# A change to a kernel

A Trainium2 kernel in Tile for eight cores. Each change is traced through the code before it is run; then its result is given, and at the end why.

## The inputs

From the reference program:

~~~python
D_MODEL = 1024
BATCH = 1
SEQ = 2048
DEPTH = 1
N_ATTN_HEADS = 4
ATTN_HEAD_DIM = 64
ATTN_V_DIM = 2 * ATTN_HEAD_DIM
ATTN_WIDTH = N_ATTN_HEADS * ATTN_V_DIM
LRU_WIDTH = D_MODEL - ATTN_WIDTH
LRU_BLOCKS = 8
LRU_BLOCK_DIM = LRU_WIDTH // LRU_BLOCKS
LRU_CONV_WIDTH = 4
LRU_CONV_LEFT = 2
LRU_C = 8.0
N_DIRECTIONS = 2
IN_WIDTH = 3 * ATTN_WIDTH + 2 * LRU_WIDTH
D_FF = 2816
FFN_CONV_WIDTH = 3
FFN_CONV_LEFT = (FFN_CONV_WIDTH - 1) // 2
Q_BLOCK = 128
NORM_EPS = 1e-6
kernel_name = "hymba_diffattn_rglru_convglu_encoder"
_drawn_inputs = setup_float32
def setup_float32(seed: int = 0) -> dict:
    key = jax.random.key(0)
    ks = jax.random.split(key, 24)
    f32 = jnp.float32
    def nrm(k, shape, scale):
        return jax.random.normal(k, shape, f32) * scale
    a0 = jax.random.uniform(ks[12], (DEPTH, N_DIRECTIONS, LRU_WIDTH), f32, 0.9, 0.999)
    s0 = a0 ** (1.0 / LRU_C)
    lru_lambda = jnp.log(s0) - jnp.log1p(-s0)
    return {
        "x": jax.random.normal(ks[0], (BATCH, SEQ, D_MODEL), f32),
        "attn_norm_g": 1.0 + nrm(ks[1], (DEPTH, D_MODEL), 0.02),
        "w_in": nrm(ks[2], (DEPTH, D_MODEL, IN_WIDTH), D_MODEL ** -0.5),
        "lambda_q1": nrm(ks[3], (DEPTH, ATTN_HEAD_DIM), 0.1),
        "lambda_k1": nrm(ks[4], (DEPTH, ATTN_HEAD_DIM), 0.1),
        "lambda_q2": nrm(ks[5], (DEPTH, ATTN_HEAD_DIM), 0.1),
        "lambda_k2": nrm(ks[6], (DEPTH, ATTN_HEAD_DIM), 0.1),
        "subln_g": 1.0 + nrm(ks[7], (DEPTH, ATTN_V_DIM), 0.02),
        "lru_conv_w": nrm(ks[8], (DEPTH, LRU_CONV_WIDTH, LRU_WIDTH), LRU_CONV_WIDTH ** -0.5),
        "lru_conv_b": nrm(ks[9], (DEPTH, LRU_WIDTH), 0.02),
        "lru_w_a": nrm(ks[10], (DEPTH, N_DIRECTIONS, LRU_BLOCKS, LRU_BLOCK_DIM, LRU_BLOCK_DIM), LRU_BLOCK_DIM ** -0.5),
        "lru_b_a": nrm(ks[11], (DEPTH, N_DIRECTIONS, LRU_WIDTH), 0.1),
        "lru_w_x": nrm(ks[13], (DEPTH, N_DIRECTIONS, LRU_BLOCKS, LRU_BLOCK_DIM, LRU_BLOCK_DIM), LRU_BLOCK_DIM ** -0.5),
        "lru_b_x": nrm(ks[14], (DEPTH, N_DIRECTIONS, LRU_WIDTH), 0.1),
        "lru_lambda": lru_lambda,
        "w_out": nrm(ks[15], (DEPTH, D_MODEL, D_MODEL), D_MODEL ** -0.5),
        "ffn_norm_g": 1.0 + nrm(ks[16], (DEPTH, D_MODEL), 0.02),
        "w_up": nrm(ks[17], (DEPTH, D_MODEL, 2 * D_FF), D_MODEL ** -0.5),
        "ffn_conv_w": nrm(ks[18], (DEPTH, FFN_CONV_WIDTH, 2 * D_FF), FFN_CONV_WIDTH ** -0.5),
        "ffn_conv_b": nrm(ks[19], (DEPTH, 2 * D_FF), 0.02),
        "w_down": nrm(ks[20], (DEPTH, D_FF, D_MODEL), D_FF ** -0.5),
        "final_norm_g": 1.0 + nrm(ks[21], (D_MODEL,), 0.02),
    }
def setup_float32(seed=0):
    import zlib
    import numpy as np
    out = dict(_drawn_inputs(seed))
    spreads = {}
    factors = {'lambda_q1': 3.932,
     'lambda_k1': 2.854,
     'lambda_q2': 8.0,
     'subln_g': 5.196,
     'lru_b_a': 5.804,
     'lru_b_x': 4.545,
     'ffn_norm_g': 4.282,
     'ffn_conv_b': 4.373,
     'final_norm_g': 2.746}
    for name, (base, spread) in spreads.items():
        noise = np.random.default_rng([zlib.crc32(name.encode()), seed]).standard_normal(out[name].shape)
        drawn = base * np.exp(spread * noise) if base else spread * noise
        out[name] = __import__('jax').numpy.asarray(drawn.astype(out[name].dtype))
    for name, factor in factors.items():
        out[name] = (out[name] * factor).astype(out[name].dtype)
    return out
def setup_inputs():
    return {k: jnp.asarray(v).astype(jnp.bfloat16) for k, v in setup_float32(0).items()}
~~~

## The kernel

This version passes the check below.

~~~python
import numpy as np
import ml_dtypes
import concourse.bass as bass
import concourse.tile as tile
from concourse.kernels.custom_comms.operand import get_peer_info
from concourse.libnrt import ArmIdentity
from concourse import mybir
BF = mybir.dt.bfloat16
F32 = mybir.dt.float32
AF = mybir.ActivationFunctionType
ALU = mybir.AluOpType
AX = mybir.AxisListType
GROUPS = [list(range(8))]
EPS = 1e-6
D = 1024
S = 2048
DFF = 2816
KB = 1024
def input_shard_spec():
    ch = ("core_a", "core_b", "hbm")
    return {
        "x": (None, ch, None),
        "lru_conv_w": (None, None, ch),
        "lru_conv_b": (None, ch),
        "lru_w_a": (None, None, ch, None, None),
        "lru_b_a": (None, None, ch),
        "lru_w_x": (None, None, ch, None, None),
        "lru_b_x": (None, None, ch),
        "lru_lambda": (None, None, ch),
    }
def _tables():
    bf = ml_dtypes.bfloat16
    t = np.arange(S)
    hi, lo = (t // 128) * 128.0, (t % 128) * 1.0
    one, zero = np.ones(S), np.zeros(S)
    aug = np.zeros((8, 3, 5, S), np.float32)
    corr = np.zeros((8, 128, 128), np.float32)
    sc = np.zeros((8, 4), np.float32)
    j = np.arange(128)[:, None]
    i = np.arange(128)[None, :]
    for r in range(8):
        c = 8.0 * 2.0 ** (-2 * (r // 2 + 1))
        aug[r, 0] = np.stack([-c * hi, -c * lo, one, one, zero])
        aug[r, 1] = -aug[r, 0]
        aug[r, 1, 2:4] = -1.0
        aug[r, 2] = np.stack([one, one, c * hi, c * lo, one])
        corr[r] = -2.0 * c * np.maximum(j - i, 0)
        sc[r] = [1.0 - r % 2, -(r % 2), 0.0 if r == 0 else 1.0, 0.0 if r == 7 else 1.0]
    return aug.astype(bf), corr.astype(bf), sc
def kernel(tc, ins, outs):
    nc = tc.nc
    with tc.tile_pool(name="sb", bufs=1) as sb, tc.tile_pool(
        name="ps", bufs=1, space=bass.MemoryType.PSUM
    ) as ps:
        ET = mybir.EngineType
        with tc.manual_schedule(engines={ET.PE, ET.Activation, ET.DVE, ET.Pool, ET.SP}):
            _body(tc, nc, ins, outs, sb, ps)
def _body(tc, nc, ins, outs, sb, ps):
    pe, act, dve, pool, sp = nc.tensor, nc.scalar, nc.vector, nc.gpsimd, nc.sync
    cnt = [0]
    def T(shape, dt, off, name):
        cnt[0] += 1
        n = f"{name}_{cnt[0]}"
        return sb.tile(shape, dt, offset=off, name=n, tag=n)
    def P(shape, bank, name, dt=F32):
        cnt[0] += 1
        n = f"{name}_{cnt[0]}"
        return ps.tile(shape, dt, offset=bank * 2048, name=n, tag=n)
    cur = [0]
    def C(shape, dt, name):
        size = int(np.prod(shape[1:])) * (2 if dt == BF else 4)
        size = (size + 31) // 32 * 32
        t = T(shape, dt, cur[0], name)
        cur[0] += size
        return t
    pid = nc.partition_id()
    aug_np, corr_np, sc_np = _tables()
    id_d = nc.inline_tensor(np.eye(128).astype(ml_dtypes.bfloat16), name="id_tab")
    aug_d = nc.inline_tensor(aug_np, name="aug_tab")
    sc_d = nc.inline_tensor(sc_np, name="sc_tab")
    ct_d = nc.inline_tensor(corr_np, name="corr_tab")
    halo_d = nc.dram_tensor("halo_rows", [8, 2, D], BF)
    ident_t = C([128, 128], BF, "ident")
    corr_t = C([128, 128], BF, "corr")
    ident, corr = ident_t[:], corr_t[:]
    ident2t = C([128, 64], BF, "ident2t")
    eps = C([128, 2], F32, "eps")
    sct = C([128, 4], F32, "sct")
    gatt = C([128, 8], BF, "gatt")
    gatt32 = C([128, 8], F32, "gatt32")
    gffn = C([128, 8], BF, "gffn")
    gffn32 = C([128, 8], F32, "gffn32")
    gsub = C([128, 1], BF, "gsub")
    gsub32 = C([128, 1], F32, "gsub32")
    gfin = C([128, D], BF, "gfin")
    cwr = C([44, 4, 128], BF, "cwr")
    cw32 = C([128, 4, 44], F32, "cw32")
    lpar = C([128, 8], BF, "lpar")
    lpar32 = C([128, 8], F32, "lpar32")
    kk = C([128, 6], F32, "kk")
    wga = C([128, 2, 64], BF, "wga")
    wgx = C([128, 2, 64], BF, "wgx")
    dg = C([128, 4, 128], BF, "dg")
    lq = C([128, 4, 64], BF, "lq")
    lp = C([128, 2, 64], F32, "lp")
    ls = C([128, 4], F32, "ls")
    fac = C([128, 1], F32, "fac")
    ssq = C([128, 4], F32, "ssq")
    mhalf = C([128, 4], F32, "mhalf")
    half = C([128, 1], F32, "half")
    rs = C([128, 16], F32, "rs")
    rso = C([128, 8], F32, "rso")
    fss = C([128, 8], F32, "fss")
    hcol = C([128, 8, 2], BF, "hcol")
    O_WOUT = 9 * KB
    assert cur[0] <= O_WOUT, cur[0]
    O_WUP = O_WOUT + 16 * KB
    O_WDN = O_WUP + 88 * KB
    O_R = O_WDN + 44 * KB
    cur[0] = O_R
    rQ = C([128, 8, 512], BF, "rQ")
    QR = C([128, 8, 256], BF, "QR")
    V = C([128, 16, 129], BF, "V")
    O_PT = cur[0]
    cur[0] += 6 * KB
    oS = [C([128, 8, 128], BF, "oS") for _ in range(2)]
    cS = [C([128, 8, 128], BF, "cS") for _ in range(2)]
    yr = C([128, 4, 256], BF, "yr")
    O_YSD = cur[0]
    ysd = C([64, 8, 256], BF, "ysd")
    xm = C([128, 2, D], BF, "xm")
    O_X2 = cur[0]
    x2 = C([128, 2, D], F32, "x2")
    O_TMP = cur[0]
    rG = T([64, 8, 256], BF, O_X2, "rG")
    win = T([128, 8, 2560], BF, O_WUP, "win")
    o = O_WUP + 44 * KB
    hT = T([128, 8, 256], BF, o, "hT")
    xs = T([128, 2, D], BF, o + 4 * KB, "xs")
    junk = T([128, 2, D], BF, o + 8 * KB, "junk")
    sV = T([128, 8, 2, 129], BF, o + 12 * KB, "sV")
    o = O_WUP + 66 * KB
    sX = T([64, 8, 256], BF, o, "sX")
    sG = T([64, 8, 256], BF, o + 4 * KB, "sG")
    sQ = T([64, 8, 512], BF, o + 8 * KB, "sQ")
    x = ins["x"]
    w_in = ins["w_in"]
    act.dma_start(out=lpar[:, 7:8], in_=ins["lru_lambda"].rearrange("o d c -> (d c) o"))
    act.dma_start(out=ident, in_=id_d[:, :])
    for t in range(2):
        sp.dma_start(out=xm[:, t, :], in_=x[0, t * 128 : (t + 1) * 128, :])
    sp.dma_start(out=gatt[:], in_=ins["attn_norm_g"][0, :].rearrange("(k p) -> p k", p=128))
    def load_win(c0, n):
        sp.dma_start(
            out=win[:, :, c0 : c0 + n], in_=w_in[0, :, c0 : c0 + n].rearrange("(k p) c -> p k c", p=128)
        )
    for c0 in (1536, 1792, 2048, 2304):
        load_win(c0, 256)
    for c0 in (0, 512):
        load_win(c0, 256)
    for i, nm in enumerate(("lambda_q1", "lambda_k1", "lambda_q2", "lambda_k2")):
        sp.dma_start(out=lq[:, i, :], in_=ins[nm][:, :].to_broadcast([128, 64]))
    pool.dma_start(out=lpar[0:64, 0:4], in_=ins["lru_conv_w"][0].rearrange("t c -> c t"))
    for d in range(2):
        pool.dma_start(out=lpar[64 * d : 64 * d + 64, 4:5], in_=ins["lru_conv_b"].rearrange("o c -> c o"))
    pool.dma_start(out=lpar[:, 5:6], in_=ins["lru_b_a"].rearrange("o d c -> (d c) o"))
    pool.dma_start(out=lpar[:, 6:7], in_=ins["lru_b_x"].rearrange("o d c -> (d c) o"))
    pool.dma_start(out=wga[0:64], in_=ins["lru_w_a"][0, :, 0].rearrange("d i j -> i d j"))
    pool.dma_start(out=wgx[0:64], in_=ins["lru_w_x"][0, :, 0].rearrange("d i j -> i d j"))
    warm = T([128, 512], BF, O_PT, "warm")
    dve.memset(warm[:], 0.0)
    dve.memset(eps[:, 0:1], EPS)
    dve.memset(mhalf[:], -0.5)
    dve.memset(half[:], 0.5)
    xr = T([128, S + 4], BF, O_WDN, "xr")
    dve.memset(xr[64:128, :], 0.0)
    pw = P([128, 512], 7, "pwarm")
    def warmup(n):
        for _ in range(n):
            pe.matmul(pw[:], warm[:, 0:128], warm[:], start=True, stop=True)
    warmup(16)
    def rstd(ap, eps=EPS):
        if eps:
            pool.tensor_scalar(ap, ap, eps, None, ALU.add)
        pool.tensor_tensor(ap, ap, mhalf[:, 0 : ap.shape[1]], ALU.pow)
    act.activation(junk[:, 0, :], xm[:, 0, :], AF.Square, scale=D**-0.5, accum_out=ssq[:, 0:1])
    dve.tensor_tensor_reduce(
        junk[:, 1, :], xm[:, 1, :], xm[:, 1, :], 1.0 / D, EPS, ALU.mult, ALU.add, ssq[:, 1:2]
    )
    dve.tensor_copy(gatt32[:], gatt[:])
    dve.tensor_copy(kk[:, 0:1], lpar[:, 7:8])
    act.activation(kk[:, 1:2], kk[:, 0:1], AF.Abs)
    act.activation(kk[:, 1:2], kk[:, 1:2], AF.Exp, scale=-1.0)
    act.activation(kk[:, 1:2], kk[:, 1:2], AF.Ln, bias=1.0)
    rstd(ssq[:, 0:1])
    rstd(ssq[:, 1:2], 0.0)
    for t in range(2):
        dve.tensor_scalar(xs[:, t, :], xm[:, t, :], ssq[:, t : t + 1], None, ALU.mult)
    for t in range(2):
        tp = [P([128, 4, 128], 2 * t + e, "tp", BF) for e in range(2)]
        for e in range(2):
            for k in range(4):
                pe.transpose(tp[e][:, k, :], xs[:, t, (4 * e + k) * 128 : (4 * e + k + 1) * 128], ident)
        for k in range(4):
            for e in range(2):
                dst, g = hT[:, 4 * e + k, t * 128 : (t + 1) * 128], gatt32[:, 4 * e + k : 4 * e + k + 1]
                if e:
                    act.activation(dst, tp[e][:, k, :], AF.Copy, scale=g)
                else:
                    dve.tensor_scalar(dst, tp[e][:, k, :], g, None, ALU.mult)
    warmup(6)
    for t_ in (wga, wgx, dg):
        dve.memset(t_[64:128], 0.0)
    dve.memset(xr[0:64, 0:2], 0.0)
    dve.memset(xr[0:64, S + 2 : S + 4], 0.0)
    dve.memset(sV[:, :, :, 128:129], 1.0)
    dve.tensor_scalar(kk[:, 2:3], kk[:, 0:1], -1.0, 0.0, ALU.mult, ALU.max)
    dve.tensor_tensor(kk[:, 3:4], kk[:, 1:2], kk[:, 2:3], ALU.add)
    dve.tensor_scalar(kk[:, 4:5], kk[:, 3:4], -4.0, None, ALU.mult)
    dve.tensor_scalar(kk[:, 5:6], kk[:, 3:4], 4.0, None, ALU.mult)
    kneg, kpos = kk[:, 4:5], kk[:, 5:6]
    nbk = [0]
    def proj(c0, name):
        nbk[0] += 1
        pg = P([128, 256], 4 + nbk[0] % 4, name)
        for k in range(8):
            pe.matmul(pg[:], win[:, k, c0 : c0 + 128], hT[:, k, :], start=k == 0, stop=k == 7)
        return pg
    def proj_qk(m):
        pg = proj(128 * m, "pq")
        for e in range(2):
            dve.tensor_copy(sQ[:, 2 * m + e, 0:256], pg[64 * e : 64 * e + 64, :])
        pg = proj(512 + 128 * m, "pk")
        for e in range(2):
            act.copy(sQ[:, 2 * m + e, 256:512], pg[64 * e : 64 * e + 64, :])
    def proj_v(t):
        nbk[0] += 1
        pv = P([128, 4, 128], 6 + t, "pv")
        for k in range(8):
            pe.matmul(
                pv[:], hT[:, k, t * 128 : (t + 1) * 128], win[:, k, 1024:1536], start=k == 0, stop=k == 7
            )
        for c in range(2):
            dve.tensor_copy(sV[:, c::2, t, 0:128], pv[:])
    def alltoall(dst, src, pattern="R p S c -> S p R c", **kw):
        with tc.collective(replica_groups=GROUPS, shared_outs=[dst], sems=1) as cc:
            (recv,) = cc.sems
            cc.remote_dma_broadcast_einops(dst, src, remote_sem=recv, rearrange=pattern, **kw)
            cc.wait_inc(recv, 16, acquire=[dst])
    xcb = T([128, S], BF, O_WDN + 5 * KB, "xcb")
    th_r = T([128, S], F32, O_WDN + 9 * KB, "th_r")
    th_i = T([128, S], BF, O_WDN + 17 * KB, "th_i")
    aa = T([128, S], F32, O_WDN + 21 * KB, "aa")
    tau = T([128, S], BF, O_WDN + 29 * KB, "tau")
    uu = T([128, S], BF, O_WDN + 33 * KB, "uu")
    hh = T([128, S], BF, O_WDN + 9 * KB, "hh")
    def conv(c):
        px = P([128, 512], c, "px")
        for t in range(4):
            pe.matmul(px[:], dg[:, t, :], xr[:, c * 512 + t : c * 512 + t + 512], start=t == 0, stop=t == 3)
        dve.tensor_scalar(xcb[:, c * 512 : c * 512 + 512], px[:], lpar32[:, 4:5], None, ALU.add)
    def gates(c):
        cs = slice(c * 512, (c + 1) * 512)
        for w, i, dst in ((wga, 5, th_r), (wgx, 6, th_i)):
            pr = P([128, 512], i - 3, "pr")
            pe.matmul(pr[:], w[:].rearrange("i d j -> i (d j)"), xcb[:, cs], start=True, stop=True)
            act.activation(dst[:, cs], pr[:], AF.Tanh, bias=lpar32[:, i : i + 1], scale=0.5)
        act.activation(aa[:, cs], th_r[:, cs], AF.Exp, bias=kneg, scale=kneg)
        act.activation(tau[:, cs], th_r[:, cs], AF.Tanh, bias=kpos, scale=kpos)
        dve.scalar_tensor_tensor(th_i[:, cs], th_i[:, cs], 1.0, xcb[:, cs], ALU.add, ALU.mult)
        dve.scalar_tensor_tensor(uu[:, cs], aa[:, cs], 0.25, aa[:, cs], ALU.mult, ALU.mult)
        dve.scalar_tensor_tensor(tau[:, cs], uu[:, cs], 0.25, tau[:, cs], ALU.add, ALU.mult)
    def lru_sqrt(c):
        cs = slice(c * 512, (c + 1) * 512)
        act.activation(tau[:, cs], tau[:, cs], AF.Sqrt)
    def lru_u(c):
        cs = slice(c * 512, (c + 1) * 512)
        dve.tensor_tensor(uu[:, cs], tau[:, cs], th_i[:, cs], ALU.mult)
    for m in range(4):
        pg = proj(1536 + 128 * m, "pxr")
        dve.tensor_copy(sX[:, 2 * m, :], pg[0:64, :])
        act.copy(sX[:, 2 * m + 1, :], pg[64:128, :])
    alltoall(xr[0:64, 2 : S + 2].rearrange("p (R c) -> p R c", R=8), sX[:])
    for c0 in (256, 768):
        pool.tensor_copy(win[0:1, 0, c0 : c0 + 1], xr[0:1, 2:3])
        load_win(c0, 256)
    for m in range(4):
        pg = proj(2048 + 128 * m, "pgr")
        for e in range(2):
            act.activation(sG[:, 2 * m + e, :], pg[64 * e : 64 * e + 64, :], AF.Gelu_apprx_tanh)
        if m == 1:
            dve.tensor_copy(lpar32[:, 4:8], lpar[:, 4:8])
            dve.tensor_copy(lpar32[0:64, 0:4], lpar[0:64, 0:4])
            dve.tensor_scalar(lpar32[:, 5:7], lpar32[:, 5:7], 0.5, None, ALU.mult)
            for h in range(2):
                hs = slice(64 * h, 64 * h + 64)
                dve.tensor_copy(ident2t[hs, :], ident[hs, hs])
                for t in range(4):
                    dve.tensor_scalar(
                        dg[0:64, t, hs], ident[0:64, 0:64], lpar32[0:64, t : t + 1], None, ALU.mult
                    )
    alltoall(rG[:], sG[:])
    for c0 in (1024, 1280):
        pool.tensor_copy(win[0:1, 0, c0 : c0 + 1], rG[0:1, 0, 0:1])
        load_win(c0, 256)
    pool.memset(rQ[64:128], 0.0)
    pool.memset(QR[64:128], 0.0)
    pool.dma_start(out=corr, in_=ct_d[bass.ds(pid, 1), :, :].rearrange("o p f -> p (o f)"))
    pool.dma_start(out=sct[:], in_=sc_d[bass.ds(pid, 1), :].to_broadcast([128, 4]))
    for t_, i in ((rQ[64:69, :, 0:256], 0), (QR[64:69, :, :], 1), (rQ[64:69, :, 256:512], 2)):
        pool.dma_start(
            out=t_, in_=aug_d[bass.ds(pid, 1), i, :, :].rearrange("o r (R t) -> (o r) R t", R=8)
        )
    conv(0)
    conv(1)
    proj_qk(0)
    gates(0)
    conv(2)
    conv(3)
    proj_qk(1)
    gates(1)
    proj_qk(2)
    gates(2)
    proj_qk(3)
    alltoall(rQ[0:64], sQ[:])
    gates(3)
    dve.tensor_tensor(lp[:], lq[:, 0:4:2, :], lq[:, 1:4:2, :], ALU.mult)
    dve.tensor_reduce(ls[:, 0:2], lp[:], AX.X, ALU.add)
    act.activation(ls[:, 2:4], ls[:, 0:2], AF.Exp)
    for c in range(4):
        lru_sqrt(c)
    proj_v(0)
    dve.tensor_copy(QR[0:64, :, :], rQ[0:64, :, 0:256])
    proj_v(1)
    alltoall(V[:].rearrange("p (R t) c -> p R (t c)", R=8), sV[:].rearrange("p S t c -> p S (t c)"))
    for c in range(4):
        lru_u(c)
    dve.tensor_tensor(ls[:, 0:1], ls[:, 2:3], ls[:, 3:4], ALU.subtract)
    dve.tensor_scalar(ls[:, 1:2], ls[:, 0:1], 0.2, None, ALU.add)
    dve.scalar_tensor_tensor(fac[:], ls[:, 1:2], sct[:, 1:2], sct[:, 0:1], ALU.mult, ALU.add)
    sp.dma_start(out=gffn[:], in_=ins["ffn_norm_g"][0, :].rearrange("(k p) -> p k", p=128))
    sp.dma_start(out=gsub[:], in_=ins["subln_g"].rearrange("o p -> p o"))
    for t in range(3):
        sp.dma_start(out=cwr[:, t, :], in_=ins["ffn_conv_w"][0, t, :].rearrange("(k p) -> k p", p=128))
    sp.dma_start(out=cwr[:, 3, :], in_=ins["ffn_conv_b"][0, :].rearrange("(k p) -> k p", p=128))
    sp.dma_start(out=gfin[:], in_=ins["final_norm_g"].rearrange("(o n) -> o n", o=1).to_broadcast([128, D]))
    wout = T([128, 8, D], BF, O_WOUT, "wout")
    w_out = ins["w_out"]
    pool.tensor_copy(wout[0:1, 0, 0:1], V[0:1, 0, 0:1])
    for f in range(4):
        sp.dma_start(out=wout[:, f, :], in_=w_out[0, 128 * f : 128 * f + 128, :])
    for r in range(8):
        sp.dma_start(
            out=wout[16 * r : 16 * r + 16, 4:8, :],
            in_=w_out[0, 512 + 64 * r : 576 + 64 * r, :].rearrange("(f p) n -> p f n", p=16),
        )
    wup = [T([128, 2, 2 * DFF], BF, O_WUP + 22 * KB * q, "wup") for q in range(4)]
    wdn = [T([128, D], BF, O_WDN + 2 * KB * f, "wdn") for f in range(22)]
    def load_wup(i, after):
        k, h = i // 2, i % 2
        dst = wup[k // 2][:, k % 2, h * DFF : (h + 1) * DFF]
        pool.tensor_copy(dst[0:1, 0:1], after)
        sp.dma_start(out=dst, in_=ins["w_up"][0, k * 128 : k * 128 + 128, h * DFF : (h + 1) * DFF])
    def load_wdn(f, after):
        dst = wdn[f][:]
        pool.tensor_copy(dst[0:1, 0:1], after)
        sp.dma_start(out=dst, in_=ins["w_down"][0, f * 128 : f * 128 + 128, :])
    steps = [(par, hf, jp) for par in range(2) for hf in range(2) for jp in range(8)]
    pts, pos = {}, {}
    def scores(g):
        par, hf, jp = steps[g]
        blocks = [par + 2 * (4 * hf + b) for b in range(4)]
        ts = slice(par * 128, par * 128 + 128)
        qv = [rQ[:, 4 * hf : 4 * hf + 4, ts], QR[:, 4 * hf : 4 * hf + 4, ts]]
        s = P([128, 2, 512], 4 * (1 - g % 2), "s")
        for jj in range(2):
            j = 2 * jp + jj
            kt = rQ[:, jp, 256 + jj * 128 : 384 + jj * 128]
            nr = sum(1 for b in blocks if b < j)
            dia = j in blocks
            if nr:
                pe.matmul(
                    s[:, jj, 0 : nr * 128], kt, qv[1][:, 0:nr, :], start=True, stop=True, skip_group_check=True
                )
            if nr < 4:
                pe.matmul(
                    s[:, jj, nr * 128 : 512], kt, qv[0][:, nr:4, :], start=True, stop=not dia,
                    skip_group_check=True,
                )
            if dia:
                pe.matmul(
                    s[:, jj, nr * 128 : nr * 128 + 128], ident, corr, start=False, stop=True,
                    skip_group_check=True,
                )
        pt = T([128, 2, 512], BF, O_PT + 2 * KB * (g % 3), "pt")
        act.activation(pt[:], s[:], AF.Exp, scale=0.125)
        pts[g] = pt
    def pv(g):
        par, hf, jp = steps[g]
        if jp == 0:
            pos[g // 8] = [P([128, 2, 129], 6 + b, "po") for b in range(2)]
        po = pos[g // 8]
        for b2 in range(2):
            for jj in range(2):
                j = 2 * jp + jj
                for e in range(2):
                    b = 2 * b2 + e
                    pe.matmul(
                        po[b2][:, e, :], pts[g][:, jj, b * 128 : (b + 1) * 128], V[:, j, :],
                        start=j == 0 and e == 0, stop=j == 15, skip_group_check=True,
                    )
        if jp == 7:
            g0 = (g // 8) * 4
            for b in range(2):
                r2 = rs[:, g0 + 2 * b : g0 + 2 * b + 2]
                dve.reciprocal(r2, po[b][:, :, 128:129])
                dve.tensor_scalar(r2, r2, fac[:, 0:1], None, ALU.mult)
                for e in range(2):
                    c = 2 * b + e
                    dve.tensor_scalar(
                        oS[par][:, 4 * hf + c, :], po[b][:, e, 0:128], rs[:, g0 + c : g0 + c + 1], None, ALU.mult
                    )
    def attn(g0, g1, fill):
        for g in range(g0, g1):
            if g + 1 < 32:
                scores(g + 1)
            if g % 2 == 0:
                load_wup(g // 2, pts[g][0:1, 0, 0:1])
            pv(g)
            for fn in fill.get(g, ()):
                fn()
    def lru_scan():
        dve.tensor_tensor_scan(hh[0:64, :], aa[0:64, :], uu[0:64, :], 0.0, ALU.mult, ALU.add)
        dve.tensor_tensor_scan(
            hh[64:128, ::-1], aa[64:128, ::-1], uu[64:128, ::-1], 0.0, ALU.mult, ALU.add
        )
    def lru_out(c):
        py = P([64, 2, 256], 2 + c % 2, "py")
        pe.matmul(py[:], ident2t[:], hh[:, c * 512 : (c + 1) * 512], start=True, stop=True)
        dve.tensor_tensor(
            ysd[:, 2 * c : 2 * c + 2, :], py[:], rG[:, 2 * c : 2 * c + 2, :], ALU.mult
        )
    def lru_send():
        alltoall(yr[:], ysd[:], "R (f p) S c -> S (R p) f c", sizes=dict(f=4))
    hf1 = T([128, 8, 128], BF, O_TMP, "hf1")
    hf2 = T([128, 8, 134], BF, O_YSD, "hf2")
    class Mix:
        def __init__(self, t):
            ob = O_WDN + 22 * KB + 7 * KB * t
            self.t = t
            self.od = T([128, 4, 128], BF, ob, "od")
            self.osq = T([128, 4, 128], BF, ob + KB, "osq")
            self.onT = T([128, 4, 128], BF, ob + 2 * KB, "onT")
            self.hs = T([128, D], BF, ob + 3 * KB, "hs")
            self.xq = T([128, D], BF, ob + 5 * KB, "xq")
        def a(self):
            t, od = self.t, self.od
            dve.tensor_tensor(od[:], cS[t][:, 0:8:2, :], cS[t][:, 1:8:2, :], ALU.add)
            self.ro = rso[:, 4 * t : 4 * t + 4]
            for h in range(4):
                if t == 0:
                    dve.tensor_tensor_reduce(
                        self.osq[:, h, :], od[:, h, :], od[:, h, :], 1.0 / 128, EPS, ALU.mult, ALU.add,
                        self.ro[:, h : h + 1],
                    )
                else:
                    act.activation(
                        self.osq[:, h, :], od[:, h, :], AF.Square, scale=128**-0.5, accum_out=self.ro[:, h : h + 1]
                    )
            rstd(self.ro, EPS * t)
        def b(self):
            od = self.od
            for h in range(4):
                dve.tensor_scalar(od[:, h, :], od[:, h, :], self.ro[:, h : h + 1], None, ALU.mult)
        def b2(self):
            od = self.od
            tq = P([128, 4, 128], 2, "tq", BF)
            for h in range(4):
                pe.transpose(tq[:, h, :], od[:, h, :], ident)
            if self.t == 0:
                dve.tensor_scalar(self.onT[:], tq[:], gsub32[:, 0:1], None, ALU.mult)
            else:
                act.activation(self.onT[:], tq[:], AF.Copy, scale=gsub32[:, 0:1])
        def c(self, i):
            t = self.t
            if i == 0:
                self.px2 = [P([128, 512], 2 + h, "px2") for h in range(2)]
            ts = slice(t * 128, (t + 1) * 128)
            h = i // 2
            for f in range(4 * (i % 2), 4 * (i % 2) + 4):
                lhs = yr[:, f, ts] if f < 4 else self.onT[:, f - 4, :]
                pe.matmul(
                    self.px2[h][:], lhs, wout[:, (f + 4) % 8, h * 512 : (h + 1) * 512], start=f == 0, stop=f == 7
                )
            if i % 2:
                hsl = slice(h * 512, (h + 1) * 512)
                dve.tensor_tensor(x2[:, t, hsl], self.px2[h][:], xm[:, t, hsl], ALU.add)
        def d(self):
            t = self.t
            self.ss = fss[:, t : t + 1]
            if t == 0:
                dve.tensor_tensor_reduce(
                    self.xq[:], x2[:, t, :], x2[:, t, :], 1.0 / D, EPS, ALU.mult, ALU.add, self.ss
                )
            else:
                act.activation(self.xq[:], x2[:, t, :], AF.Square, scale=D**-0.5, accum_out=self.ss)
            rstd(self.ss, EPS * t)
        def e(self):
            t, hs = self.t, self.hs
            if t == 0:
                dve.tensor_scalar(hs[:], x2[:, t, :], self.ss, None, ALU.mult)
            else:
                act.activation(hs[:], x2[:, t, :], AF.Copy, scale=self.ss)
        def f(self):
            tp = P([128, 8, 128], 2, "tpn", BF)
            for k in range(8):
                pe.transpose(tp[:, k, :], self.hs[:, k * 128 : (k + 1) * 128], ident)
            for k in range(8):
                g = gffn32[:, k : k + 1]
                if self.t == 0:
                    dve.tensor_scalar(hf1[:, k, :], tp[:, k, :], g, None, ALU.mult)
                elif k % 2:
                    dve.tensor_scalar(hf2[:, k, 5:133], tp[:, k, :], g, None, ALU.mult)
                else:
                    act.activation(hf2[:, k, 5:133], tp[:, k, :], AF.Copy, scale=g)
    def ffn_params():
        pc = P([128, 4, 44], 3, "pc", BF)
        for i in range(4):
            pe.transpose(pc[:, i, :], cwr[:, i, :], ident[0:44, 0:44])
        dve.tensor_copy(cw32[:], pc[:])
        dve.tensor_copy(gffn32[:], gffn[:])
        dve.tensor_scalar(gsub32[:], gsub[:], 0.8, None, ALU.mult)
    scores(0)
    fill = {0: [lru_scan], 8: [lambda: lru_out(0), lambda: lru_out(1)], 9: [lambda: lru_out(2), lambda: lru_out(3)],
            10: [lru_send], 12: [ffn_params]}
    attn(0, 16, fill)
    alltoall(cS[0][:], oS[0][:])
    m0, m1 = Mix(0), Mix(1)
    attn(16, 32, {18: [m0.a], 19: [m0.b], 20: [m0.b2], 22: [lambda: m0.c(0)], 23: [lambda: m0.c(1)], 24: [lambda: m0.c(2)],
                  25: [lambda: m0.c(3)], 26: [m0.d], 28: [m0.e], 29: [m0.f]})
    alltoall(cS[1][:], oS[1][:])
    gt1 = T([128, 22, 128], BF, O_R, "gt1")
    gt2 = T([128, 22, 132], BF, O_R + 6 * KB, "gt2")
    nfb = [0]
    def up(hsrc, n, gt, g0, fill):
        m = n - 2
        prev = None
        def finish(f, ac, gl):
            act.activation(gl[:, 0:m], ac[:, 0, 0:m], AF.Gelu_apprx_tanh)
            pool.tensor_tensor(gt[:, f, g0 : g0 + m], gl[:, 0:m], ac[:, 1, 0:m], ALU.mult)
        for f in range(22):
            nfb[0] += 1
            i = nfb[0]
            pu = P([128, 2, n], (0, 1, 4, 5)[i % 4], "pu")
            ac = T([128, 2, 132], F32, O_R + 12 * KB + 1056 * (i % 6), "ac")
            gl = T([128, 132], BF, O_R + 12 * KB + 6336 + 288 * (i % 6), "gl")
            fis = (f, f + 22)
            for half, fi in enumerate(fis):
                for k in range(8):
                    pe.matmul(
                        pu[:, half, :], wup[k // 2][:, k % 2, fi * 128 : (fi + 1) * 128], hsrc[:, k, :],
                        start=k == 0, stop=k == 7,
                    )
            for half, fi in enumerate(fis):
                act.activation(
                    ac[:, half, 0:m], pu[:, half, 1 : m + 1], AF.Identity,
                    bias=cw32[:, 3, fi : fi + 1], scale=cw32[:, 1, fi : fi + 1],
                )
            for tap in (0, 2):
                for half, fi in enumerate(fis):
                    dve.scalar_tensor_tensor(
                        ac[:, half, 0:m], pu[:, half, tap : tap + m], cw32[:, tap, fi : fi + 1], ac[:, half, 0:m],
                        ALU.mult, ALU.add,
                    )
            if prev:
                finish(*prev)
            prev = (f, ac, gl)
            for fn in fill.get(f, ()):
                fn()
        finish(*prev)
    def halo():
        with tc.collective(replica_groups=GROUPS, shared_outs=[halo_d[:, :, :]], sems=2) as cc:
            for i, src in enumerate((m0.hs[0:1, :], m1.hs[127:128, :])):
                cc.remote_dma_broadcast_einops(
                    halo_d[:, i, :], src, remote_sem=cc.sems[i], repeat="R p c -> S (R p) c"
                )
                cc.wait_inc(cc.sems[i], 16, acquire=[halo_d[:, i, :]])
        with nc.allow_non_contiguous_dma(reason="halo"):
            for i, off in ((0, 7), (1, 1)):
                sp.dma_start(
                    out=hcol[:, :, i],
                    in_=halo_d[bass.ds((pid + off) % 8, 1), 1 - i, :].rearrange("o (k p) -> p (o k)", p=128),
                )
    def halo_in():
        for i, col in ((0, 0), (1, 133)):
            dve.scalar_tensor_tensor(
                hf2[:, :, col], hcol[:, :, i], sct[:, 2 + i : 3 + i], gffn32[:], ALU.mult, ALU.mult
            )
        dve.tensor_copy(hf2[:, :, 1:3], hf1[:, :, 0:2])
        dve.tensor_copy(hf2[:, :, 3:5], hf1[:, :, 126:128])
    def wd(f0, f1):
        def run():
            for f in range(f0, f1):
                load_wdn(f, hf2[0:1, 0, 133:134] if f >= 11 else cS[1][0:1, 0, 0:1])
        return run
    up(hf1, 128, gt1, 1, {2: [m1.a], 4: [m1.b], 6: [m1.b2, wd(0, 3)], 7: [lambda: m1.c(0), wd(3, 6)], 8: [lambda: m1.c(1)],
                          9: [lambda: m1.c(2)], 10: [lambda: m1.c(3)], 11: [m1.d, wd(6, 11)], 13: [m1.e, halo], 15: [m1.f],
                          20: [halo_in, wd(11, 22)]})
    up(hf2, 134, gt2, 0, {})
    pool.tensor_copy(gt1[:, :, 0:128:127], gt2[:, :, 0:4:3])
    by_logical = {}
    for k in range(128):
        a = ArmIdentity(k, n=128)
        by_logical[a.logical] = a.pa
    def route(logical):
        info = get_peer_info(by_logical[logical], by_logical[logical - logical % 8])
        return info.peer_pid, info.peer_routing_id, info.peer_dma_mask
    ev = [T([128, 8, D], BF, O_WUP + 20 * KB + 16 * KB * t, "ev") for t in range(2)]
    with tc.collective(replica_groups=GROUPS, shared_outs=[ev[0][:], ev[1][:]], sems=2) as cc:
        cc.wait_entry_barrier(synchronizes=[])
        for t in (1, 0):
            gsrc = gt2[:, :, 4:132] if t else gt1
            pd = [P([128, 512], (6 if t else 2) + h, "pd") for h in range(2)]
            xo = T([128, D], F32, O_WUP + 4 * KB * t, "xo")
            jk = T([128, D], BF, O_WUP + 8 * KB + 2 * KB * t, "jk")
            fin = T([128, D], BF, O_WUP + 12 * KB + 2 * KB * t, "fin")
            xg = T([128, D], F32, O_WUP + 52 * KB + 4 * KB * t, "xg")
            fs = fss[:, 2 + 3 * t : 5 + 3 * t]
            for h in range(2):
                hsl = slice(h * 512, (h + 1) * 512)
                for f in range(22):
                    pe.matmul(
                        pd[h][:], gsrc[:, f, :], wdn[f][:, hsl], start=f == 0, stop=f == 21
                    )
                dve.tensor_tensor(xo[:, hsl], pd[h][:], x2[:, t, hsl], ALU.add)
                act.activation(jk[:, hsl], xo[:, hsl], AF.Square, scale=D**-0.5, accum_out=fs[:, h : h + 1])
                if h == 0:
                    pool.tensor_scalar(fs[:, 2:3], fs[:, 0:1], EPS, None, ALU.add)
                dve.tensor_tensor(xg[:, hsl], xo[:, hsl], gfin[:, hsl], ALU.mult)
            pool.tensor_tensor(fs[:, 2:3], fs[:, 2:3], fs[:, 1:2], ALU.add)
            rstd(fs[:, 2:3], 0.0)
            act.activation(fin[:, 512:D], xg[:, 512:D], AF.Copy, scale=fs[:, 2:3])
            dve.tensor_scalar(fin[:, 0:512], xg[:, 0:512], fs[:, 2:3], None, ALU.mult)
            rows = outs[0][0].rearrange("(r t p) n -> t p r n", r=8, t=2)[t]
            for arm in tc.SwitchCoreId([mybir.EngineType.Pool, mybir.EngineType.SP], n=128):
                r = arm.logical % 8
                if r:
                    to, chip, mask = route(arm.logical)
                    cc.remote_dma(
                        ev[t][:, r, :], fin[:], remote_sem=cc.sems[t], pid=to, routing_id=chip, dma_engine_mask=mask
                    )
                else:
                    sp.dma_start(out=rows[:, 0, :], in_=fin[:])
                    got = sum(route(arm.logical + q)[2].bit_count() for q in range(1, 8))
                    cc.wait_inc(cc.sems[t], got, acquire=[ev[t][:, 1:8, :]])
                    sp.dma_start(out=rows[:, 1:8, :], in_=ev[t][:, 1:8, :])
~~~

## The check

Each version is built for the chip and then run in the instruction-level simulator with its race detector on. The run must end, and the outputs must be finite and agree with the reference within bounds. A version can fail by a data race, a semaphore race, a deadlock, NaN or inf, wrong values, a read of memory that it has not written, or a refusal by the build. The simulator fills memory that was never written with NaN and refuses most reads of bytes that still belong to an earlier tile. Tile gives a tile its slot at its first write; tiles of one tag take their slots in the order in which the code first writes them, while other ready work may be reordered; a deadlock over slots is found when the kernel is built.

## Change 1, to the kernel above

~~~diff
--- before.py
+++ after.py
@@ -111,6 +111,14 @@
     rs = C([128, 16], F32, "rs")
     rso = C([128, 8], F32, "rso")
     fss = C([128, 8], F32, "fss")
+    ones2 = C([128, 2], BF, "ones2")
+    nmx = C([128, 2], BF, "nmx")
+    gd = C([1, 4], F32, "gd")
+    flag = C([1, 1], mybir.dt.int32, "flag")
+    mx = C([128, 16, 4], F32, "mx")
+    mxb = C([128, 16], F32, "mxb")
+    nmax = C([128, 16], BF, "nmax")
+    nmaxT = C([16, 128], BF, "nmaxT")
     hcol = C([128, 8, 2], BF, "hcol")
     O_WOUT = 9 * KB
     assert cur[0] <= O_WOUT, cur[0]
@@ -124,6 +132,7 @@
     O_PT = cur[0]
     cur[0] += 6 * KB
     oS = [C([128, 8, 128], BF, "oS") for _ in range(2)]
+    O_CS = cur[0]
     cS = [C([128, 8, 128], BF, "cS") for _ in range(2)]
     yr = C([128, 4, 256], BF, "yr")
     O_YSD = cur[0]
@@ -174,6 +183,9 @@
     dve.memset(half[:], 0.5)
     xr = T([128, S + 4], BF, O_WDN, "xr")
     dve.memset(xr[64:128, :], 0.0)
+    dve.memset(ones2[:], 0.0)
+    dve.memset(ones2[0:64, 0:1], 1.0)
+    dve.memset(ones2[64:128, 1:2], 1.0)
     pw = P([128, 512], 7, "pwarm")
     def warmup(n):
         for _ in range(n):
@@ -333,6 +345,10 @@
     dve.tensor_copy(QR[0:64, :, :], rQ[0:64, :, 0:256])
     proj_v(1)
     alltoall(V[:].rearrange("p (R t) c -> p R (t c)", R=8), sV[:].rearrange("p S t c -> p S (t c)"))
+    sq = T([128, 4, 512], BF, O_CS, "sq")
+    for h in range(2):
+        qk = rQ[0:64, 4 * h : 4 * h + 4, :]
+        dve.tensor_tensor(sq[64 * h : 64 * h + 64], qk, qk, ALU.mult)
     for c in range(4):
         lru_u(c)
     dve.tensor_tensor(ls[:, 0:1], ls[:, 2:3], ls[:, 3:4], ALU.subtract)
@@ -367,7 +383,7 @@
         sp.dma_start(out=dst, in_=ins["w_down"][0, f * 128 : f * 128 + 128, :])
     steps = [(par, hf, jp) for par in range(2) for hf in range(2) for jp in range(8)]
     pts, pos = {}, {}
-    def scores(g):
+    def scores(g, again=False):
         par, hf, jp = steps[g]
         blocks = [par + 2 * (4 * hf + b) for b in range(4)]
         ts = slice(par * 128, par * 128 + 128)
@@ -392,12 +408,12 @@
                     s[:, jj, nr * 128 : nr * 128 + 128], ident, corr, start=False, stop=True,
                     skip_group_check=True,
                 )
-        pt = T([128, 2, 512], BF, O_PT + 2 * KB * (g % 3), "pt")
+        pt = pts[g] if again else T([128, 2, 512], BF, O_PT + 2 * KB * (g % 3), "pt")
         act.activation(pt[:], s[:], AF.Exp, scale=0.125)
         pts[g] = pt
     def pv(g):
         par, hf, jp = steps[g]
-        if jp == 0:
+        if jp == 0 and g // 8 not in pos:
             pos[g // 8] = [P([128, 2, 129], 6 + b, "po") for b in range(2)]
         po = pos[g // 8]
         for b2 in range(2):
@@ -424,6 +440,8 @@
         for g in range(g0, g1):
             if g + 1 < 32:
                 scores(g + 1)
+            if g == 0:
+                norms()
             if g % 2 == 0:
                 load_wup(g // 2, pts[g][0:1, 0, 0:1])
             pv(g)
@@ -530,8 +548,51 @@
         dve.tensor_copy(cw32[:], pc[:])
         dve.tensor_copy(gffn32[:], gffn[:])
         dve.tensor_scalar(gsub32[:], gsub[:], 0.8, None, ALU.mult)
+    def norms():
+        pn = P([128, 16, 2], 2, "pn")
+        for i in range(16):
+            blk = sq[:, i // 4, (i % 4) * 128 : (i % 4) * 128 + 128]
+            pe.matmul(pn[:, i, :], blk, ones2[:], start=True, stop=True, skip_group_check=True)
+        pv4 = pn[:].rearrange("p (R s t) h -> p s R t h", s=2, t=2)
+        for i in range(2):
+            dve.tensor_reduce(nmx[:, i : i + 1], pv4[:, i], AX.XYZ, ALU.max)
+    def bound():
+        pm = P([1, 2, 128], 3, "pm")
+        for i in range(2):
+            pe.matmul(pm[:, i, :], nmx[:, i : i + 1], ident, start=True, stop=True, skip_group_check=True)
+        dve.tensor_reduce(gd[:, 0:2], pm[:], AX.X, ALU.max)
+        dve.tensor_tensor(gd[:, 2:3], gd[:, 0:1], gd[:, 1:2], ALU.mult)
+        dve.tensor_scalar(flag[:], gd[:, 2:3], (60.0 * 8.0) ** 2, None, ALU.is_gt)
+    def guard(g1):
+        unsafe = nc.values_load(flag[:], min_val=0, max_val=1)
+        with tc.If(unsafe > 0):
+            for B in range(16):
+                R, ts = B // 2, slice((B % 2) * 128, (B % 2) * 128 + 128)
+                pr = [P([128, 512], b, "prow") for b in range(4)]
+                for j in range(16):
+                    out = pr[j // 4][:, (j % 4) * 128 : (j % 4) * 128 + 128]
+                    q = rQ[:, R, ts] if j <= B else QR[:, R, ts]
+                    kt = rQ[:, j // 2, 256 + (j % 2) * 128 : 384 + (j % 2) * 128]
+                    pe.matmul(out, q, kt, start=True, stop=j != B, skip_group_check=True)
+                    if j == B:
+                        pe.matmul(out, corr, ident, start=False, stop=True, skip_group_check=True)
+                for b in range(4):
+                    dve.tensor_reduce(mx[:, B, b : b + 1], pr[b][:], AX.X, ALU.max)
+            dve.tensor_reduce(mxb[:], mx[:], AX.X, ALU.max)
+            dve.tensor_scalar(nmax[:], mxb[:], -1.0, None, ALU.mult)
+            pT = P([16, 128], 0, "pT", BF)
+            pe.transpose(pT[:], nmax[:], ident)
+            dve.tensor_copy(nmaxT[:], pT[:])
+            for row in (rQ[68:69, :, 0:256], QR[68:69, :, :]):
+                sp.dma_start(
+                    out=row.rearrange("o R (a q) -> (o R) a q", a=2), in_=nmaxT[:].rearrange("(R a) q -> R a q", a=2)
+                )
+            for g in range(g1):
+                scores(g)
+                pv(g)
+            scores(g1, again=True)
     scores(0)
-    fill = {0: [lru_scan], 8: [lambda: lru_out(0), lambda: lru_out(1)], 9: [lambda: lru_out(2), lambda: lru_out(3)],
+    fill = {0: [bound, lru_scan], 3: [lambda: guard(4)], 8: [lambda: lru_out(0), lambda: lru_out(1)], 9: [lambda: lru_out(2), lambda: lru_out(3)],
             10: [lru_send], 12: [ffn_params]}
     attn(0, 16, fill)
     alltoall(cS[0][:], oS[0][:])
~~~

### Trace

1. Hunks in order.
 - Constants `ones2`, `nmx`, `gd`, `flag`, `mx`, `mxb`, `nmax`, `nmaxT` are added before `O_WOUT`.
 - `O_CS` names the offset of `cS[0]`.
 - Three memsets fill `ones2`.
 - `sq` [128,4,512] BF is placed at `O_CS` and written by two VectorE multiplies of `rQ[0:64]`.
 - `scores` gains `again`, which reuses `pts[g]`.
 - `pv` keeps an existing `pos[g//8]`.
 - `attn` calls `norms()` at g=0.
 - `norms` uses bank 2, `bound` uses bank 3, and `guard` holds a `tc.If` using banks 0-3, the score banks, the `O_PT` slots and `po`.
 - `fill` puts `bound` at 0 and `guard(4)` at 3.

2. Constant space, in bytes.
 - `ident`, `corr`, `ident2t`: 640. `eps`, `sct`: 64. Six gain tiles: 192. `gfin` 2048, `cwr` 1024, `cw32` 704.
 - `lpar`, `lpar32`, `kk`: 96. `wga`, `wgx`: 512. `dg` 1024, `lq` 512, `lp` 512.
 - `ls`, `fac`, `ssq`, `mhalf`, `half`: 160. `rs` 64, `rso` and `fss` 64, `hcol` 32. The old sum is 7648.
 - New: 32·4 + 256 + 64 + 32 + 256 = 736. The total is 8384, under 9216, so the assert holds.

3. Does `sq` fit? It takes 4·512·2 = 4096 bytes and `cS` holds two 2048-byte tiles, so it ends exactly where `yr` begins. Its last reader is `norms()` at g=0, while `alltoall(cS[0][:], oS[0][:])` is issued after `attn(0, 16, fill)`. Peers write this area through a collective that lists it in `shared_outs`; the body of that handshake is not printed. Locally, the uses of `sq` precede the first use of `cS`.

4. Are the two multiplies legal? Both inputs are the same `rQ[0:64]` slice, so their start quadrants agree. The output starts at partition 0 or 64 and spans 64 partitions. `rQ` arrived by the collective before the `QR` copy. The later reader multiplies by `ones2`, whose column 0 covers partitions 0-63 and column 1 covers 64-127, matching h=0 and h=1.

5. `norms` indices: i=0 takes `sq[:,0,0:128]` (q, first half), i=2 takes columns 256:384 (k), and i=15 takes `sq[:,3,384:512]`. In `(R s t)` with s=2 and t=2, i = 4R+2s+t, so s separates q from k correctly. `pn` uses 128 bytes in bank 2. At g=0 the score tiles sit in banks 4-5 (g=0) and 0-1 (g=1), and `po` in 6-7. The maximum is written to BF16 in SBUF, which is a max and not a sum.

6. `bound`: a [128,1] stationary operand and `ident` give a [1,128] row per i, 1024 bytes in bank 3. Each matmul starts and stops on its own columns, so cleared bits lose no partial sum. `gd[:,2:3]` is max|q|² times max|k|². With unit-scale projections |q|² is near 64, with maxima perhaps 130; 130² = 16900 against 480² = 230400. `flag` should be 0 and the branch should not execute. Numerical damage from the branch is therefore not expected; its construction still has to succeed.

7. `guard(4)` runs at the end of loop trip g=3. By then `scores(4)` has made `pts[4]` at `O_PT + 2 KB * (4 % 3)`, slot 1, in score banks 4-5. `pv(3)` has read `pts[3]` in slot 0. `pts[4]` has not been read yet: trip g=4 will run `load_wup(2, pts[4][0:1, 0, 0:1])` and `pv(4)`.

8. PSUM inside the branch: `prow` takes banks 0-3. The earlier occupants (`s` of odd g, `pn`, `pm`) have no later reader. The four `prow` tiles of block B are reduced before the next B replaces them, and `pT` in bank 0 follows block 15. The repeated `pv` keeps the open `po` through `g // 8 not in pos`, and its first matmul has `start` set, so that accumulation restarts in the same tile. No old tile is overwritten while needed here.

9. The probability slots inside the branch: `for g in range(g1): scores(g); pv(g)` with `again=False`.
 - g=0: a new `pt` at slot 0. The previous owner `pts[3]` finished with `pv(3)`.
 - g=1: a new `pt` at slot 1, bytes `O_PT+2048` to `O_PT+4096`. Is the previous owner finished? The owner is `pts[4]`.
 - g=2: slot 2, formerly `pts[2]`, finished.
 - g=3: slot 0 again, after the new `pts[0]` was read by `pv(0)`.
 - Then `scores(4, again=True)` writes the original `pts[4]` object, not a new tile.

10. The remaining accessors of `pts[4]`, in code order, are that second `act.activation(pt[:], s[:], AF.Exp, ...)` inside the branch, then `load_wup(2, ...)` and the `pv(4)` matmuls after it. A tile's release depends on all its accessors, so `pts[4]` gives up slot 1 only after `pv(4)`. The new tile of step 9, g=1, needs those same bytes at its first write, which is the ACT Exp of the branch's `scores(1)`.

11. Can the order bend to let the release come first? The body runs under `tc.manual_schedule` over PE, Activation, DVE, Pool and SP, and a Tile `If` is one unit that outside instructions cannot enter. The branch's Exp for g=1 precedes the second Exp for g=4 on ACT, and the branch precedes `pv(4)` on PE. So slot 1 waits for `pv(4)`, while `pv(4)` stands after the branch that waits for slot 1. That is a cycle. A not-taken branch does not remove it, since slots are assigned at build.

12. Does the passing code anywhere return to an older tile after a newer overlapping one is written? In the plain loop, `scores(4)` takes slot 1 after `pv(1)` has read `pts[1]`; `hh` takes the bytes of `th_r` after `gates(3)`; `wdn` f≥11 comes after `halo_in`. All are strict handovers. The return to `pts[4]` is the only one of its kind.

13. Remaining places: `nmaxT` is filled before the row DMAs, and `flag` is written on VectorE before `values_load`. The implementation of `values_load` and of overlap handling for fixed offsets is not printed.

14. The weighing: arithmetic, banks and space close. The one fault is slot 1 of `O_PT`, claimed by the branch's g=1 tile while `pts[4]` still has accessors after it. It holds on every schedule and would be met at build, as a slot deadlock. If fixed-offset overlaps were merely ordered by dependencies, the untaken branch would leave `pts[4]` intact and the version would pass. The forecast is a deadlock.

Verdict before the run: it deadlocks (chance of passing: 30 in 100).

### Result

The version deadlocked.

~~~text
concourse.bass_interp.DeadlockException: Deadlock detected!
Tile pt_216_1209 (needed by I-1210, InstActivation from kernel.py::412) is waiting for a slot of tag 'pt_216' (without tag= or offset=, a tile's tag is its name) of pool 'sb' (bufs=1); live tiles on the bytes of that tag's free slots: pt_147_756.
If tiles on the same bytes must be live at the same time, give one of them other bytes, for example with offset= or a larger ring window.
Core 0, ins I-1211, InstMatmult from kernel.py::424 deadlocked waiting for instruction I-1210, InstActivation from kernel.py::412 to complete in instruction I-1211
Core 0, ins I-1212, InstMatmult from kernel.py::424 deadlocked waiting for instruction I-1210, InstActivation from kernel.py::412 to complete in instruction I-1212
Core 0, ins I-1212, InstMatmult from kernel.py::424 deadlocked waiting for instruction I-1211, InstMatmult from kernel.py::424 to start in instruction I-1212
Core 0, ins I-1213, InstMatmult from kernel.py::424 deadlocked waiting for instruction I-1212, InstMatmult from kernel.py::424 to start in instruction I-1213
Core 0, ins I-1215, InstMatmult from kernel.py::424 deadlocked waiting for instruction I-1210, InstActiv
~~~

## Trying a fix

Steps 9 to 11 found this fault. Counting names, `pt_147` is `pts[4]` from trip g=3, and `pt_216` is the branch's g=1 tile, whose Exp is I-1210 at line 412. The branch must stay off slot `g1 % 3`.

~~~diff
--- before.py
+++ after.py
@@ -384,5 +384,5 @@
     steps = [(par, hf, jp) for par in range(2) for hf in range(2) for jp in range(8)]
     pts, pos = {}, {}
-    def scores(g, again=False):
+    def scores(g, again=False, slot=None):
         par, hf, jp = steps[g]
         blocks = [par + 2 * (4 * hf + b) for b in range(4)]
@@ -409,5 +409,6 @@
                     skip_group_check=True,
                 )
-        pt = pts[g] if again else T([128, 2, 512], BF, O_PT + 2 * KB * (g % 3), "pt")
+        slot = g % 3 if slot is None else slot
+        pt = pts[g] if again else T([128, 2, 512], BF, O_PT + 2 * KB * slot, "pt")
         act.activation(pt[:], s[:], AF.Exp, scale=0.125)
         pts[g] = pt
@@ -589,5 +590,5 @@
                 )
             for g in range(g1):
-                scores(g)
+                scores(g, slot=(g1 + 1 + g % 2) % 3)
                 pv(g)
             scores(g1, again=True)
~~~

With g1 = 4 the branch uses slots 2, 0, 2, 0; their earlier owners `pts[2]` and `pts[3]` are finished, and each branch tile is read by `pv(g)` before its slot returns. Slot 1 stays with `pts[4]`, so the cycle is gone and no space is added. The main risk is a fault the deadlock hid: the two row DMAs from `nmaxT`, or the handling of tiles across the `If`. The branch should stay untaken, which favours a pass. Chance of passing: 77 in 100.

The patched version was refused by the build.

~~~text
ValueError: I-1186: neuron-cc cannot compile the DMA traced at kernel.py:588. Its destination access pattern on rQ_40_148 is [[512, 8], [1, 256]] ([step, count] in elements, after Bass reshaped it to match the other side), starting at element 278528. Dim 0 has a step of 512, but dim 0 on SB visits partitions, which are 4096 elements apart in this tensor. To stay inside one partition, make that partition dim 0 with a count of 1 and put the steps in later dims, for example tile[p : p + 1, :].rearrange("o (a b) -> o a b", b=...). To visit several partitions, step a multiple of 4096 elements, or issue one DMA for each step of dim 0.
~~~

### A second try, on top of the first

The run shows no slot deadlock in its message; the build now refuses a DMA that the deadlock had hidden. `rQ` holds 8·512 = 4096 elements per partition, so start 278528 is 68·4096, row 68. The change's `row.rearrange("o R (a q) -> (o R) a q", a=2)` drops the partition dim of count 1 and makes `R`, step 512 and count 8, dim 0; the reshaped [1, 256] is `a` and `q` merged. The `QR` row in the same loop repeats the slip with a step of 256. The source `nmaxT[:].rearrange("(R a) q -> R a q", a=2)` has a related one: its later dim `a` steps a partition, which the Trainium skill's DMA page says mis-addresses. A repair must keep partitions in dim 0 on both sides. One DMA per block, `nmaxT[B : B + 1, :]` into row 68 of each tile, does this for all three.

~~~diff
--- before.py
+++ after.py
@@ -585,8 +585,8 @@
             pe.transpose(pT[:], nmax[:], ident)
             dve.tensor_copy(nmaxT[:], pT[:])
-            for row in (rQ[68:69, :, 0:256], QR[68:69, :, :]):
-                sp.dma_start(
-                    out=row.rearrange("o R (a q) -> (o R) a q", a=2), in_=nmaxT[:].rearrange("(R a) q -> R a q", a=2)
-                )
+            for B in range(16):
+                R, ts = B // 2, slice((B % 2) * 128, (B % 2) * 128 + 128)
+                for row in (rQ, QR):
+                    sp.dma_start(out=row[68:69, R, ts], in_=nmaxT[B : B + 1, :])
             for g in range(g1):
                 scores(g, slot=(g1 + 1 + g % 2) % 3)
~~~

Each of the 32 DMAs moves 128 contiguous elements from one partition to one partition, so no step of dim 0 is left to refuse, and block B = 2R + a still lands at columns 128a of group R. No SBUF is added. The remaining risks are another refusal further on inside the branch and the semaphore accounting of 32 DMAs in the `If`. The flag should stay 0, so values should agree with the reference. Chance of passing: 80 in 100.

The patched version passed the check.

The build now accepts the kernel and the check passes, so the slot deadlock and the refused row DMAs are gone; the patched version was not run on a chip. The pass does not show the guarded values: by step 6 `flag` should be 0, so the branch likely stayed idle. Inside it, the redone trips rotate over two probability slots instead of three, and two row DMAs become 32. The destination and source hunks of those DMAs were not tested apart.

## Why change 1 failed

The rule is the first message's: tiles on the same bytes cannot be live together. The plain loop kept `g % 3` safe, because `pv(1)` had read `pts[1]` before `scores(4)` took its slot.

The second rule is the build's: on an SBUF operand dim 0 visits partitions, so moves along a row belong in later dims. The change brought in the row DMAs that break it.

On a chip. The build stops while the instructions are being ordered, so no program exists and nothing reaches a chip.

The trace in hindsight. Steps 9 to 11 decided it and hold. Step 14's "The one fault is slot 1 of `O_PT`" is too strong, because the branch held a second fault in its row DMAs, which the deadlock hid and the next build refused at the destination. For the same reason step 14's "the version would pass" is false: without the deadlock the build would still have refused those DMAs. The deadlock settles the doubt in step 14 about fixed-offset overlaps being "merely ordered by dependencies": an older live tile blocks the slot. Step 13 noted of the row DMAs only that `nmaxT` is filled first and examined neither view. The source view `"(R a) q -> R a q"` steps a whole partition in its second dimension, which mis-addresses on a chip by the Trainium skill's DMA page; the message names only the destination, and the effect of that source view was not run. The patched version keeps partitions in dim 0 on both sides.

To carry over. When a change redoes earlier loop trips while a later trip's tile still has readers or writers to come, compute the byte slot of each redone tile and check that none falls on the live tile, even if the redo sits in a branch that is not expected to run. Check in that branch, too, that each SBUF side of a DMA keeps its partitions in dim 0.
